# A change to a kernel

A Trainium2 kernel in raw Bass. Each change is traced through the code before it is run; then its result is given, and at the end why.

## The inputs

From the reference program:

~~~python
D_MODEL = 2048
BATCH = 1
SEQ = 256
DEPTH = 1
ATTN_WIDTH = D_MODEL // 2
ATTN_HEAD_DIM = 128
N_ATTN_HEADS = ATTN_WIDTH // ATTN_HEAD_DIM
SSM_WIDTH = D_MODEL - ATTN_WIDTH
SSM_HEAD_DIM = 64
N_SSM_HEADS = SSM_WIDTH // SSM_HEAD_DIM
N_SSM_GROUPS = 2
SSM_HEADS_PER_GROUP = N_SSM_HEADS // N_SSM_GROUPS
D_STATE = 128
SSM_CONV = 4
SSM_CHUNK = 256
SSM_CONV_CH = SSM_WIDTH + 2 * N_SSM_GROUPS * D_STATE
MOBA_BLOCK = 256
MOBA_TOPK = 3
MOBA_Q_CHUNK = 32
REL_BUCKETS = 32
REL_MAX_DIST = 128
FFN_DIM = 5632
FFN_CONV = 3
IN_COLS = 3 * ATTN_WIDTH + 2 * SSM_WIDTH + 2 * N_SSM_GROUPS * D_STATE + N_SSM_HEADS
EPS = 1e-6
GRID_W = 64
MEM_LEN = 256
NA_HEADS = 8
NA_HEAD_DIM = 128
NA_WIDTH = NA_HEADS * NA_HEAD_DIM
NA_ROWS_MAX = 8
NA_COLS = 16
MLA_HEADS = 8
MLA_Q_RANK = 512
MLA_KV_RANK = 256
MLA_NOPE_DIM = 128
MLA_ROPE_DIM = 64
MLA_V_DIM = 128
MLA_QK_DIM = MLA_NOPE_DIM + MLA_ROPE_DIM
MLA_WIDTH = MLA_HEADS * MLA_V_DIM
ROPE_THETA = 10000.0
Q_BLOCK = 128
X_HEADS = 4
def setup_inputs(seed=0):
    out = dict(first_inputs(seed))
    for name, value in second_inputs(seed + 1).items():
        if name != "x":
            out[name + "_2"] = value
    return out
def setup_inputs(seed=0):
    import zlib
    import numpy as np
    out = dict(_drawn_inputs(seed))
    spreads = {}
    factors = {'norm_mix_g': 2.761,
     'conv_ssm_b': 8.0,
     'd_skip': 4.111,
     'ssm_norm_g': 3.47,
     'norm_ffn_g': 3.278,
     'conv_ffn_b': 8.0,
     'ln_mix_2': 2.926,
     'q_norm_2': 8.0,
     'kv_norm_2': 4.916,
     'na_out_norm_2': 5.122,
     'mla_out_norm_2': 5.479,
     'ln_mem_2': 8.0,
     'mem_norm_2': 8.0,
     'ln_ffn_2': 5.037,
     'final_norm_2': 2.789}
    for name, (base, spread) in spreads.items():
        noise = np.random.default_rng([zlib.crc32(name.encode()), seed]).standard_normal(out[name].shape)
        drawn = base * np.exp(spread * noise) if base else spread * noise
        out[name] = __import__('jax').numpy.asarray(drawn.astype(out[name].dtype))
    for name, factor in factors.items():
        out[name] = (out[name] * factor).astype(out[name].dtype)
    return out
~~~

## The kernel

This version passes the check below. Parts that the changes do not touch are left out, as marked.

~~~python
from contextlib import ExitStack
import numpy as np
import concourse.bass as bass
from concourse import mybir
F32 = mybir.dt.float32
F32R = mybir.dt.float32r
I32 = mybir.dt.int32
ALU = mybir.AluOpType
ACT = mybir.ActivationFunctionType
AX_X = mybir.AxisListType.X
P = 128
D = 2048
# ... lines 13 to 17 left out
TILE = 2048
HALF = TILE // 2
RAW = 4
# ... lines 21 to 48 left out
ADA_AT, ADA_TURN, ADA_LAST, ADA_SEM = [], [], [], []
# ... lines 50 to 112 left out
def block_program(nc, stream, ada, xT, memT, vecs, consts, onehot, relb, rpb_dram, fin_row, out, rel_small,
                  rel_dram, k_dram, v_dram):
    ctx = ExitStack()
    with ctx:
        def sb(name, shape, dt=F32):
            return ctx.enter_context(nc.sbuf_tensor(name, shape, dt))
        def sem(name):
            return ctx.enter_context(nc.semaphore(name))
        raw = sb("raw", [P, RAW, TILE])
        w_hi = sb("w_hi", [P, SLOTS, HALF], F32R)
        w_lo = sb("w_lo", [P, SLOTS, HALF], F32R)
        res = sb("res", [P, 16, S])
        a_both = sb("a_both", [P, 16, 2, S], F32R)
        a_hi, a_lo = a_both[:, :, 0, :], a_both[:, :, 1, :]
        arena = sb("arena", [P, 15 * 1024])
        work = sb("work", [P, 4096])
        rstd = sb("rstd", [P, 3 * S])
        vec = sb("vec", [P, NVEC])
        con = sb("con", [P, NCONST])
        ones = sb("ones", [P, P])
        mod = sb("mod", [P, 6, 16])
        small = sb("small", [P, 64])
        stage_v = sb("stage_v", [P, 1024])
        dts = sb("dts", [P, 12, 32])
        def region(r, chunks=8, at=0):
            a = r * 2048 + at * S
            return arena[:, a:a + chunks * S].rearrange("p (c t) -> p c t", t=S)
        hidden = arena[:, 0:FC * S].rearrange("p (c t) -> p c t", t=S)
        ada_acc = arena[:, 11264:13312]
        gain_row = arena[:, 11264:13312].rearrange("p (q n) -> p q n", q=4)
        q_r, k_r = region(0), region(1)
        v_r = arena[:, 4096:6144].rearrange("p (t n) -> p t n", t=2)
        xs_r, z_r, bc_r = region(3), region(4), region(5, 4)
        ckv_r, qn_r, kn_r = region(3), region(4), region(5)
        v2_r = arena[:, 12288:14336].rearrange("p (t n) -> p t n", t=2)
        qx_r, kx_r = region(0, 16), region(2, 16)
        vx_r = arena[:, 8192:12288].rearrange("p (t n) -> p t n", t=2)
        tab_hot, tab_rel = arena[0:32, 6144:6656], arena[0:32, 6656:6664]
        sq = work[:, 0:2048].rearrange("p (r n) -> p r n", r=2)
        tmp = work[:, 2048:4096].rearrange("p (r n) -> p r n", r=2)
        bias = work[:, 0:1024].rearrange("p (r n) -> p r n", r=2)
        logit = work[:, 1024:2048].rearrange("p (r n) -> p r n", r=2)
        prob = work[:, 2048:3072].rearrange("p (r n) -> p r n", r=2)
        probT = work[:, 3072:4096].rearrange("p (r n) -> p r n", r=2)
        conv = work[:, 0:2048].rearrange("p (r c t) -> p r c t", r=2, t=S)
        mix_m = work[:, 768:1536].rearrange("p (r n) -> p r n", r=2)
        seg_in = work[:, 1536:2304].rearrange("p (r n) -> p r n", r=2)
        gram = work[:, 2304:3072].rearrange("p (g n) -> p g n", g=2)
        ps = ctx.enter_context(nc.psum_tensor("ps", [P, 8, 512], F32))
        tab_row = stage_v[0:8, 0:REL]
        dt_row = stage_v[0:16, REL:REL + S]
        def xtok(t, lo, n):
            half, at = lo // 512, lo % 512
            return stage_v[:, lo:lo + n] if t == 0 else v_r[:, half, 512 + at:512 + at + n]
        scratch = arena[:, 14336:15360]
        row_a, row_b, row_c = rstd[:, 0:S], rstd[:, S:2 * S], rstd[:, 2 * S:3 * S]
        def part(k):
            return stage_v[:, k * S:(k + 1) * S]
        def part2(k):
            return scratch[:, k * S:(k + 1) * S]
        fin_ln = small[:, 48:64]
        fin_sq, fin_v, fin_u, fin_y = small[:, 48:56], small[:, 56:58], small[:, 58:60], small[:, 60:62]
        def res_tok(q):
            return res[:, 4 * q:4 * q + 4, :].rearrange("p (t c) n -> p t (c n)", t=2)
        def turned_quad(q):
            return ps[:, 4 + 2 * (q % 2):6 + 2 * (q % 2), :]
        def tok(i, t):
            return small[:, 40 + 4 * i + t:41 + 4 * i + t]
        def over_chunks(row, n):
            return row.unsqueeze(1).broadcast_to([P, n, S])
        def sq2(k, n=4):
            return sq[:, k % 2, 0:n * S].rearrange("p (c t) -> p c t", t=S)
        def tmp_of(k):
            return tmp[:, k % 2, :].rearrange("p (c t) -> p c t", t=S)
        def head_gain(h):
            return col("na_g", h) if h < 8 else col("mla_g", h - 8)
        def x_out():
            return ps[:, 6:8, :].rearrange("p b (c t) -> p (b c) t", t=S)
        def ffn_pair(p):
            return work[:, 2048 + p % 4 * 512:2560 + p % 4 * 512].rearrange("p (c t) -> p c t", t=S)
        def early(k):
            return arena[:, 10240 + k * S:10240 + (k + 1) * S]
        def ada_part(p):
# ... lines 196 to 202 stand in the diff
        ada_landed = [sem(f"ada_landed{i}") for i in range(4)]
        hi_ready, lo_ready = sem("hi_ready"), sem("lo_ready")
        half_used = sem("half_used")
        evac = [sem("evac0"), sem("evac1")]
        evac_b = sem("evac_b")
        ones_ready = sem("ones_ready")
        ada_used, ada_summed, mod_ready = sem("ada_used"), sem("ada_summed"), sem("mod_ready")
        dve_step = sem("dve_step")
        acc_out, dts_ready, zsq_ready = sem("acc_out"), sem("dts_ready"), sem("zsq_ready")
        tmp_ready, ah_ready, al_ready = sem("tmp_ready"), sem("ah_ready"), sem("al_ready")
        hid_ready, hs_ready, hl_ready = sem("hid_ready"), sem("hs_ready"), sem("hl_ready")
        silu_ready = sem("silu_ready")
        scr_stored, rel_landed = sem("scr_stored"), sem("rel_landed")
        rel_ps, rel_row = sem("rel_ps"), sem("rel_row")
        bias_landed = [sem("bias_landed0"), sem("bias_landed1")]
        spill = [sem("spill0"), sem("spill1")]
        reload_done, y_scaled = sem("reload_done"), sem("y_scaled")
        s_ready, max_ready, exp_done, p_ready = (sem("s_ready"), sem("max_ready"),
                                                 sem("exp_done"), sem("p_ready"))
        pt_ready, pt_copied, o_ready, o_evac = (sem("pt_ready"), sem("pt_copied"),
                                                sem("o_ready"), sem("o_evac"))
        c_ready = sem("c_ready")
        dt_exp, dt_done = sem("dt_exp"), sem("dt_done")
        dt_copied, dt_turned = sem("dt_copied"), sem("dt_turned")
        xt_ready, xt_copied, gram_ready, gram_masked = (sem("xt_ready"), sem("xt_copied"),
                                                        sem("gram_ready"), sem("gram_masked"))
        seg_ready, seg_summed, decay_ready, m_ready, y_ready, y_done = (
            sem("seg_ready"), sem("seg_summed"), sem("decay_ready"), sem("m_ready"),
            sem("y_ready"), sem("y_done"))
        rot_ready, rot_done, win_added = sem("rot_ready"), sem("rot_done"), sem("win_added")
        out_ready, out_scaled, s_out = sem("out_ready"), sem("out_scaled"), sem("s_out")
        s_gain, rt_ready, rt_copied = sem("s_gain"), sem("rt_ready"), sem("rt_copied")
        last_y, fsq_ready, fin_ready = sem("last_y"), sem("fsq_ready"), sem("fin_ready")
        sq2_ready, sq2_done = sem("sq2_ready"), sem("sq2_done")
        r_ready, r_summed, row_ready = sem("r_ready"), sem("r_summed"), sem("row_ready")
        tok_ps, tok_ready = sem("tok_ps"), sem("tok_ready")
        last_res, last_sq = sem("last_res"), sem("last_sq")
        fs_ready, fh_ready, fl_ready = sem("fs_ready"), sem("fh_ready"), sem("fl_ready")
        xr_ready, mod_scaled = sem("xr_ready"), sem("mod_scaled")
        lc_ready, two_added = sem("lc_ready"), sem("two_added")
        fg_ready, hsq_ready, gs_ready = sem("fg_ready"), sem("hsq_ready"), sem("gs_ready")
        def col(name, i=0, n=1):
            return vec[:, V0[name] + i:V0[name] + i + n]
        def const(name, a=0, b=None):
            width = dict(CONST)[name]
            return con[:, C0[name] + a:C0[name] + (width if b is None else b)]
        def acc(G):
            return ps[:, 2 * (G % 2):2 * (G % 2) + 2, :].rearrange("p b (c t) -> p (b c) t", t=S)
        def acc_two(g):
            return ps[:, 4 * (g % 2):4 * (g % 2) + 4, :].rearrange("p c (a t) -> p c a t", t=S)
        def low_sums(g):
            return work[:, 2048 + g % 2 * 1024:3072 + g % 2 * 1024].rearrange("p (c t) -> p c t", t=S)
        def acc_tok(G):
            return ps[:, 2 * (G % 2):2 * (G % 2) + 2, :]
        def acc_b(c):
            return ps[:, 4 + 2 * c:6 + 2 * c, :].rearrange("p b (c t) -> p (b c) t", t=S)
        def ada_slot(n):
            at = ADA_AT[n] - 15360
            return arena[:, ADA_AT[n]:ADA_AT[n] + 1024] if at < 0 else work[:, 3072 + at:4096 + at]
        def head_out(u, chunks):
            if chunks == 1:
                return ps[:, 6 + u % 2:7 + u % 2, 0:S]
            return acc(u)[:, 0:chunks, :]
        def head_state(c):
            return ps[:, 4 + c % 2, 0:S]
        def raw_half(h):
            return raw[:, h // 2 % RAW, h % 2 * HALF:(h % 2 + 1) * HALF]
        block = ctx.enter_context(nc.Block())
# ... lines 271 to 280 stand in the diff
                if n == ADA_Z:
                    sp.wait_ge(sq2_done, 4)
                if ADA_AT[n] == 10240 and n < ADA_Q + 4:
                    sp.wait_ge(gram_ready, 2)
                if ADA_AT[n] == 15360 and n < ADA_Q + 4:
                    sp.wait_ge(al_ready, al_before("mix") + 4)
                if n == ADA_X:
                    sp.wait_ge(r_ready, NORM["mixs"])
                sp.dma_start(ada_slot(n), ada[n]).then_inc(ada_landed[ADA_SEM[n]], 16)
# ... lines 290 to 296 stand in the diff
            stream_tile(1, True)
            mem_quad(2)
            mem_quad(3)
            stream_tile(2, True)
            stream_tile(3, True)
            ada_row(0)
            ada_row(1)
            issued = 2
            for t in range(4, T0["up"]):
# ... lines 306 to 311 stand in the diff
                    q = t - 14
                    sp.dma_start(res[:, 4 * q:4 * q + 4, :], xT[:, 4 * q:4 * q + 4, :]).then_inc(s_res[q], 16)
                done = rows_by(max(2 * t - 9, -1))
                until = min(160, done + 4)
                for n in range(issued, until):
                    ada_row(n)
                issued = max(issued, until)
            for n in range(issued, 160):
                ada_row(n)
            for t in range(93, 101):
                stream_tile(t)
            with sp.Fori(0, 8) as g:
                for s in range(8):
                    stream_tile(101 + s, i=g, step=8)
                    if s % 2 == 0:
                        n = g * 4 + (160 + s // 2)
                        sp.wait_ge(ada_used, n - 1)
                        sp.dma_start(ada_slot(160 + s // 2 % 2), ada[n]).then_inc(ada_landed[s // 2 % 2], 16)
            def stream_tiles(a, b):
                turns = (b - a) // 4
                with sp.Fori(0, turns) as g:
                    for s in range(4):
                        stream_tile(a + s, i=g)
                for t in range(a + 4 * turns, b):
                    stream_tile(t)
            stream_tiles(165, T0["down"] + 6)
            stream_tiles(T0["down"] + 6, T0["win2"])
            for t in range(T0["win2"], T0["win2"] + 6):
                stream_tile(t)
            stream_tiles(T0["win2"] + 6, T0["gu"])
            for t in range(T0["gu"], T0["gu"] + 6):
                stream_tile(t)
            sp.wait_ge(o_ready, 28)
            sp.wait_ge(ada_summed, 6)
            sp.dma_start(gain_row, fin_row.rearrange("p (q n) -> p q n", q=4)).then_inc(s_gain, 16)
            stream_tiles(T0["gu"] + 6, TILES)
            def result(q, t):
                sp.dma_start(out[t * P:(t + 1) * P, 512 * q:512 * q + 512], res_tok(q)[:, t, :]).then_inc(s_out, 16)
            for k in range(4):
                sp.wait_ge(out_scaled, k + 1)
                result(k // 2, k % 2)
                sp.wait_ge(out_ready, k + 1)
                result(2 + k // 2, k % 2)
            sp.wait_ge(s_out, 128)
        @block.gpsimd
        def _(pool):
            pool.memset(ones[:, :], 1.0).then_inc(ones_ready, 1)
            def low_part(h, i=None):
                pool.wait_ge(hi_ready, h + 1 if i is None else i * 8 + (h + 1))
                pool.tensor_tensor(w_lo[:, h % SLOTS], raw_half(h), w_hi[:, h % SLOTS].bitcast(F32),
                                   ALU.subtract).then_inc(lo_ready, 1)
            with pool.Fori(0, TILES // 4) as i:
                for h in range(8):
                    low_part(h, i)
            for h in range(TILES // 4 * 8, 2 * TILES):
                low_part(h)
        @block.scalar
        def _(act):
# ... lines 370 to 380 stand in the diff
                         raw[:, tile_slot, (base % 2) * HALF:(base % 2 + 1) * HALF]).then_inc(hi_ready, 1)
            def his(base, n, h=None):
                for i in range(n):
                    hi(h, base + i)
            def group_done(halves):
                act.wait_ge(half_used, halves)
            def gained(dst, src, gain, n=4):
                for j in range(n):
                    ins = act.activation(dst[:, j, :], src[:, j, :], ACT.Copy, scale=gain(j))
                return ins
            def square2(k, src, n=4):
                if k >= 2:
                    act.wait_ge(sq2_done, k - 1)
                act.activation(sq2(k, n), src, ACT.Square).then_inc(sq2_ready, 1)
            def res_quad(q):
                return res[:, 4 * q:4 * q + 4, :]
            def operand(name, q, at, free):
                k = tmp_before(name) + q
                act.wait_ge(tmp_ready, k + 1)
                act.wait_ge(half_used, free)
                act.copy(a_hi[:, at:at + 4, :], tmp_of(k)).then_inc(ah_ready, 1)
            def load_bias(u, kind, h):
                slot = bias[:, u % 2, :]
                if kind == "moba":
                    for qt in range(2):
                        src = bass.AP(rel_dram.tensor, h * P * REL + S - 1 - P * qt, [[REL - 1, P], [1, S]])
                        act.dma_start(slot[:, qt * S:(qt + 1) * S], src).then_inc(bias_landed[u % 2], 16)
                else:
                    for qt in range(2):
                        for a in range(2):
                            off = (7 * h + 3 - 2 * qt - a) * GRID * NA_W + GRID - 1
                            src = bass.AP(rpb_dram.tensor, off,
                                          [[NA_W - 1, GRID], [GRID * NA_W, 4], [1, GRID]])
                            dst = slot[a * GRID:(a + 1) * GRID, qt * S:(qt + 1) * S]
                            act.dma_start(dst.rearrange("p (r c) -> p r c", c=GRID), src)\
                               .then_inc(bias_landed[u % 2], 16)
            def exp_head(u):
                act.wait_ge(max_ready, u + 1)
                src = logit[:, u % 2, :] if u < 16 else ps[:, 4 + u % 2, :]
                for qt in range(2):
                    ins = act.activation(prob[:, u % 2, qt * S:(qt + 1) * S], src[:, qt * S:(qt + 1) * S],
                                         ACT.Exp, bias=small[:, 4 * (u % 2) + qt:4 * (u % 2) + qt + 1],
                                         scale=1.0 if u < 16 else 192 ** -0.5,
                                         accum_out=small[:, 8 + 4 * (u % 2) + qt:9 + 4 * (u % 2) + qt])
                ins.then_inc(exp_done, 1)
                if u < 6:
                    load_bias(u + 2, "moba", u + 2)
                elif 8 <= u < 14:
                    load_bias(u + 2, "na", u + 2 - 8)
            def copies(u):
                act.wait_ge(pt_ready, u + 1)
                act.copy(probT[:, u % 2, :], ps[:, 6 + u % 2, :]).then_inc(pt_copied, 1)
            def head_operand(u, queries, at, gain, free):
                act.wait_ge(o_ready, u + 1)
                o = ps[:, 6 + u % 2, 0:S]
                act.activation(queries, o, ACT.Square).then_inc(hsq_ready, 1)
                act.wait_ge(half_used, free)
                act.activation(a_hi[:, at, :], o, ACT.Copy, scale=gain).then_inc(ah_ready, 1)
            act.dma_start(vec[:, :], vecs).then_inc(s_vec, 16)
            act.dma_start(tab_hot, onehot).then_inc(rel_landed, 16)
            act.dma_start(tab_rel, relb).then_inc(rel_landed, 16)
            act.wait_ge(s_vec, 16)
            act.activation(small[:, 16:32], col("c", 0, 16), ACT.Silu).then_inc(c_ready, 1)
            memory = region(0, 16)
            his(0, 1)
            for q in range(4):
                act.wait_ge(s_mem[q], 16)
                if q >= 2:
                    act.wait_ge(al_ready, q - 1)
                gained(tmp_of(q), memory[:, 4 * q:4 * q + 4, :], lambda j: col("mem_g", 4 * q + j)).then_inc(tmp_ready, 1)
                operand("mem", q, 4 * q, 0)
                his(1 + q, 1)
            square2(0, memory[:, 0:4, :])
            square2(1, memory[:, 4:8, :])
            act.dma_start(con[:, :], consts).then_inc(s_const, 16)
            def spill_out(g, dst):
                G = G0["xk"] + g
                act.wait_ge(evac[G % 2], G // 2 + 1)
                act.dma_start(dst, stage(g)).then_inc(spill[g % 2], 16)
            def half_out(hs):
# ... lines 461 to 653 left out
            def ffn_silu(par, G, i=None):
                act.wait_ge(evac[G % 2], G // 2 + 1 if i is None else i + (G // 2 + 1))
# ... lines 656 to 676 left out
            def second_sums(name, g, i=None):
                halves = H0[name] + 8 * g + 8
                act.wait_ge(half_used, halves if i is None else i * 16 + halves)
                taken = g - 1 if name == "up" else 22 + g - 3
                if taken > 0:
                    act.wait_ge(two_added, taken if i is None else i * 2 + taken)
# ... lines 683 to 866 left out
            def gate_silu(par, g, i=None):
                act.wait_ge(gs_ready, g + 1 if i is None else i * 2 + (g + 1))
# ... lines 869 to 883 left out
            def gate_two(g, i=None):
                h = None if i is None else i * 16
# ... lines 886 to 902 left out
            def fin2_square(q):
                if q < 3:
                    residual_ready("down2")(q)
                for t in range(2):
# ... lines 907 to 910 left out
                    at = 2048 + q % 2 * 1024 + 512 * t
                    act.activation(work[:, at:at + 512], res_tok(q)[:, t, :], ACT.Square,
# ... lines 913 to 925 left out
        def _(pe):
            def wait_half(h, i=None, step=0):
                pe.wait_ge(lo_ready, h + 1 if i is None else i * step + (h + 1))
            def half_T(h, out4, c0, first, last, chunks=4, inc=True):
                for k in range(2):
                    for f in range(chunks):
                        w = slice(k * 512 + f * P, k * 512 + (f + 1) * P)
                        o = out4[:, f, :]
                        pe.matmul(o, w_hi[:, h % SLOTS, w], a_hi[:, c0 + k, :], start=first and k == 0 and f % 2 == 0,
# ... lines 935 to 940 left out
            def half_two(h, g, c0, first, last):
                for k in range(2):
                    for f in range(4):
                        w = slice(k * 512 + f * P, k * 512 + (f + 1) * P)
                        o = acc_two(g)[:, f]
                        pe.matmul(o, w_hi[:, h % SLOTS, w], a_both[:, c0 + k], start=first and k == 0,
# ... lines 947 to 950 left out
            def group_two(name, g, i=None):
                G, h0 = G0[name] + g, H0[name] + 8 * g
                n = G // 2
                pe.wait_ge(evac[G % 2], n if i is None else i + n)
# ... lines 955 to 957 left out
            def half_N(h, out2, c0, first, last, width=512):
                for k in range(2):
                    for t in range(2):
                        w = slice(k * 512, k * 512 + width)
                        a = slice(t * P, (t + 1) * P)
                        pe.matmul(out2[:, t, 0:width], a_hi[:, c0 + k, a], w_hi[:, h % SLOTS, w],
                                  start=first and k == 0, stop=False, skip_group_check=True)
# ... lines 965 to 971 left out
            def group(kind, G, h0, al=None, i=None, chunks=4):
                n = G // 2
                pe.wait_ge(evac[G % 2], n if i is None else i + n) if (i is not None or n) else None
                for s in range(8):
                    wait_half(h0 + s, i, 16)
                    if al is not None and s % 2 == 0:
# ... lines 978 to 982 left out
            def groups(kind, name, a, b, al=None):
                G, h = G0[name], H0[name]
                if al is not None:
# ... lines 986 to 995 left out
            def half_of(kind, name, n, per=8, c0=0, al=None):
# ... lines 997 to 1001 left out
                if al is not None and s % 2 == 0:
# ... lines 1003 to 1007 left out
            def ada_sum(s, bank=7, at=0):
# ... lines 1009 to 1013 left out
                for c in range(16):
                    mm = pe.matmul(ps[:, bank, at + c:at + c + 1], ada_acc[:, c * P:(c + 1) * P], ones[:, 0:1],
# ... lines 1016 to 1034 left out
            for n in range(64):
# ... lines 1036 to 1039 left out
                if n == 40:
                    pe.wait_ge(s_const, 16)
# ... lines 1042 to 1058 left out
            for k in range(16):
                w = slice(k * 16, (k + 1) * 16)
# ... lines 1061 to 1145 left out
            def scores(u):
# ... lines 1147 to 1153 left out
                for qt in range(2):
                    o = ps[:, 4 + u % 2, qt * S:(qt + 1) * S]
                    a = slice(qt * P, (qt + 1) * P)
# ... lines 1157 to 1245 left out
            def down(name, hs0):
                G, base = G0[name], H0[name]
                outs_tok = [[acc_tok(G), acc_tok(G + 1)], [ps[:, 4:6, :], ps[:, 6:8, :]]]
                sets = [G % 2, (G + 1) % 2]
                def step(half, n, i, first, last):
                    par = n % 2
                    base_n = base + 4 * n
                    pe.wait_ge(hl_ready, hs0 + n + 1 if i is None else i * 2 + (hs0 + n + 1))
                    for s in range(4):
                        cg, kp = s // 2, s % 2
                        if first and kp == 0 and half == 0:
                            pe.wait_ge(evac[sets[cg]], (G + cg) // 2)
                        if first and s == 0 and half == 0 and name == "down":
                            pe.wait_ge(mod_ready, len(ADA_ORDER))
                        if first and kp == 0 and half == 1 and name == "down":
                            pe.wait_ge(evac[sets[cg]], (G + cg) // 2 + 1)
                        wait_half(base_n + s, i, 8)
                        if name == "down":
                            half_two(base_n + s, cg, par * 4 + 2 * kp, first and kp == 0, last and kp == 1)
                        else:
                            half_N(base_n + s, outs_tok[half][cg], par * 4 + 2 * kp, first and kp == 0,
                                   last and kp == 1)
                for half in range(2):
                    n0 = 11 * half
                    step(half, n0, None, True, False)
                    with pe.Fori(0, 5) as i:
                        step(half, n0 + 1, i, False, False)
                        step(half, n0 + 2, i, False, False)
# ... lines 1274 to 1404 left out
            def values_x(u):
# ... lines 1406 to 1411 left out
                for c in range(4):
                    for kt in range(2):
                        w = slice((4 * x + c) * P, (4 * x + c + 1) * P)
# ... lines 1415 to 1469 left out
        def _(dve):
# ... lines 1471 to 1474 left out
            def settle(extra=None):
                dve.wait_ge(dve_step, linked[0] if extra is None else extra + linked[0])
# ... lines 1477 to 1500 left out
            def ada_mod(s, bank=7, at=0):
                dve.wait_ge(ada_summed, s + 1)
                sl = ADA_ORDER[s]
                dve.tensor_tensor(mod[:, s, :], ps[:, bank, at:at + 16], col("b_ada", 16 * sl, 16), ALU.add)\
# ... lines 1505 to 1511 left out
            def root(v, u, y):
# ... lines 1513 to 1517 left out
                for _ in range(3):
# ... lines 1519 to 1537 left out
            def low(name, q, at, src):
                dve.wait_ge(ah_ready, al_before(name) + q + 1)
                dve.tensor_tensor(a_lo[:, at:at + 4, :], src, a_hi[:, at:at + 4, :].bitcast(F32),
                                  ALU.subtract).then_inc(al_ready, 1)
            def low_of_ring(name, q, at):
                low(name, q, at, tmp_of(tmp_before(name) + q))
# ... lines 1544 to 1593 left out
            def head_low(u, at, gain, n):
                dve.wait_ge(ah_ready, n)
                dve.scalar_tensor_tensor(out=a_lo[:, at, :], in0=ps[:, 6 + u % 2, 0:S], scalar=gain,
                                         in1=a_hi[:, at, :].bitcast(F32), op0=ALU.mult, op1=ALU.subtract)\
# ... lines 1598 to 1601 left out
            def residual(q, src, halves, signal, gate=None):
                dve.wait_ge(half_used, halves)
                r = res[:, 4 * q:4 * q + 4, :]
                if gate is None:
# ... lines 1606 to 1648 left out
            dve.wait_ge(s_vec, 16)
# ... lines 1650 to 1708 left out
            dve.wait_ge(s_const, 16)
# ... lines 1710 to 1887 left out
            def both_sums(g, n, i=None):
                dve.wait_ge(lc_ready, n + 1 if i is None else i * 2 + (n + 1))
                o = acc_two(g)[:, :, 0, :]
                dve.tensor_tensor(o, o, low_sums(g), ALU.add).then_inc(two_added, 1)
                dve.wait_ge(two_added, n + 1 if i is None else i * 2 + (n + 1))
            def up_conv(g, i=None, extra=None):
                G = G0["up"] + g
                both_sums(g, g, i)
                if g >= 2:
                    dve.wait_ge(hid_ready, g - 1 if i is None else i * 2 + (g - 1))
                def column(name, n, k):
                    if i is None:
# ... lines 1900 to 1903 left out
            def up_gate(g, i=None):
                base = 3 + g + 1
                dve.wait_ge(silu_ready, base if i is None else i * 2 + base)
                o = hidden[:, 2 * g:2 * g + 2, :] if i is None else hidden[:, bass.ds(i * 4 + 2 * g, 2), :]
# ... lines 1908 to 1925 left out
            def up_turn(g0, i=None):
                for g in range(g0, g0 + 2):
                    up_conv(g, i, None if i is None else i * PER_TURN)
# ... lines 1929 to 1944 left out
            def residual_row(q, src, halves, signal, count, row):
# ... lines 1946 to 1950 left out
                dve.wait_ge(signal, count)
# ... lines 1952 to 2155 left out
            def swiglu(g, i=None):
                G, base = G0["gu"] + g, 25 + g + 1
                dve.wait_ge(silu_ready, base if i is None else i * 2 + base)
                o = hidden[:, 2 * g:2 * g + 2, :] if i is None else hidden[:, bass.ds(i * 4 + 2 * g, 2), :]
# ... lines 2160 to 2211 left out
def _down_tiles(w):
    w = w.reshape(11, 4, P, 2, 2, 512)
    return w.transpose(3, 0, 4, 2, 1, 5).reshape(-1, P, TILE)
# ... lines 2215 to 2223 left out
    after = (p[:, None] > p[None, :]).astype(np.float32)
# ... lines 2225 to 2246 left out
def _layout(a):
    w_in = a["w_in"][0]
    dt = np.zeros((P, TILE), np.float32)
# ... lines 2250 to 2257 left out
    ukv = _tiles(ukv, 512, 2).reshape(2, 2, P, HALF).transpose(0, 2, 1, 3).reshape(2, P, TILE)
    up = a["w_up"][0]
    stream = np.concatenate([
# ... lines 2261 to 2284 left out
    vecs = np.concatenate([parts[n] for n, _ in VEC], axis=1)
# ... lines 2286 to 2288 left out
    return {"stream": stream, "ada": ada, "xT": turned(a["x"]), "memT": turned(a["mem_2"]), "vecs": vecs,
# ... lines 2290 to 2307 left out
~~~

## The check

Each version is built for the chip and then run in the instruction-level simulator with its race detector on. The run must end, and the outputs must be finite and agree with the reference within bounds. A version can fail by a data race, a semaphore race, a deadlock, NaN or inf, wrong values, a read of memory that it has not written, or a refusal by the build. The simulator fills memory that was never written with NaN and refuses most reads of bytes that still belong to an earlier tile.

## Change 1, to the kernel above

~~~diff
--- before.py
+++ after.py
@@ -196,7 +196,7 @@
             return ps[:, 4 + 2 * p:6 + 2 * p, :].rearrange("p b n -> p (b n)")
         def stage(g):
             return arena[:, 4096 + g % 2 * 1024:5120 + g % 2 * 1024]
-        s_const, s_vec, first_landed = sem("s_const"), sem("s_vec"), sem("first_landed")
+        s_const, s_vec = sem("s_const"), sem("s_vec")
         s_res = [sem(f"s_res{q}") for q in range(4)]
         s_mem = [sem(f"s_mem{q}") for q in range(4)]
         raw_landed = [sem(f"raw_landed{i}") for i in range(RAW)]
@@ -271,10 +271,13 @@
         @block.sync
         def _(sp):
             def stream_tile(t, first=False, i=None, step=4):
-                if not first:
-                    sp.wait_ge(lo_ready, 2 * t - 2 * RAW + 2 if i is None else i * 2 * step + (2 * t - 2 * RAW + 2))
-                sp.dma_start(raw[:, t % RAW], stream[t if i is None else i * step + t])\
-                  .then_inc(raw_landed[t % RAW], 16)
+                for k in range(2):
+                    if not first:
+                        n = 2 * t - 2 * RAW + 1 + k
+                        sp.wait_ge(lo_ready, n if i is None else i * 2 * step + n)
+                    at = slice(k * HALF, (k + 1) * HALF)
+                    sp.dma_start(raw[:, t % RAW, at], stream[t if i is None else i * step + t][:, at])\
+                      .then_inc(raw_landed[t % RAW], 16)
             def ada_row(n):
                 if ADA_LAST[n] is not None:
                     sp.wait_ge(ada_used, ADA_LAST[n] + 1)
@@ -290,7 +293,7 @@
             def mem_quad(q):
                 sp.dma_start(region(0, 16)[:, 4 * q:4 * q + 4, :], memT[:, 4 * q:4 * q + 4, :])\
                   .then_inc(s_mem[q], 16)
-            sp.dma_start(raw[:, 0, 0:HALF], stream[0][:, 0:HALF]).then_inc(first_landed, 16)
+            sp.dma_start(raw[:, 0, 0:HALF], stream[0][:, 0:HALF]).then_inc(raw_landed[0], 16)
             mem_quad(0)
             sp.dma_start(raw[:, 0, HALF:TILE], stream[0][:, HALF:TILE]).then_inc(raw_landed[0], 16)
             mem_quad(1)
@@ -306,6 +309,8 @@
                 if t == T0["dt"]:
                     sp.wait_ge(lo_ready, 2 * t - 2 * RAW + 2)
                     sp.dma_start(raw[:, t % RAW, 0:2 * P], stream[t][:, 0:2 * P]).then_inc(raw_landed[t % RAW], 16)
+                    sp.dma_start(raw[:, t % RAW, HALF:HALF + P], stream[t][:, HALF:HALF + P])\
+                      .then_inc(raw_landed[t % RAW], 16)
                 else:
                     stream_tile(t)
                 if 14 <= t < 18:
@@ -370,11 +375,8 @@
             def hi(h, base):
                 n = base if h is None else h + base
                 tile_slot = (base // 2) % 4
-                count = 16 * (base // 8 + 1)
-                if h is None and base == 0:
-                    act.wait_ge(first_landed, 16)
-                else:
-                    act.wait_ge(raw_landed[tile_slot], count if h is None else h * 2 + count)
+                count = 32 * (base // 8) + 16 * (base % 2 + 1)
+                act.wait_ge(raw_landed[tile_slot], count if h is None else h * 4 + count)
                 if h is not None or base >= SLOTS:
                     act.wait_ge(half_used, n - SLOTS + 1)
                 act.copy(w_hi[:, base % 4],
~~~

### Trace

1. The hunks, in order.
 - Hunk 1 drops the semaphore `first_landed`.
 - Hunk 2 turns `stream_tile`'s single 2048-column DMA into two DMAs of `HALF` = 1024 columns. Each has its own `lo_ready` wait, and both increment `raw_landed[t % RAW]` by 16.
 - Hunk 3 makes the first half of tile 0 increment `raw_landed[0]` instead of `first_landed`.
 - Hunk 4 adds a second DMA to the dt tile, into `raw[:, t % RAW, HALF:HALF + P]`, also on `raw_landed[t % RAW]`.
 - Hunk 5 changes `hi`: the count becomes `32 * (base // 8) + 16 * (base % 2 + 1)`, the loop scale becomes `h * 4`, and the special case for base 0 goes.

2. Does any printed line still use `first_landed`? Its printed uses were the declaration, the tile 0 DMA and the wait in `hi`, and the diff replaces all three. Parts of the kernel are left out, so a use there cannot be excluded, but no printed line shows one.

3. Do the totals of `raw_landed` add up? Slot 0 takes tile 0, then tile 4, then tile 8.
 - Tile 0 brings 16 + 16, so the value reaches 32. Base 0 waits for 16 and base 1 waits for 32.
 - Tile 4 holds bases 8 and 9. Their waits are 32 + 16 = 48 and 64, and the increments reach 64.
 - Base 10 belongs to tile 5 in slot 1. It waits for 48, and slot 1 has had 32 from tile 1 and gets 32 more.
 - In a loop `h` counts halves. Eight halves are four tiles, one per slot, so each slot gains 32 and `8 * 4` = 32.
 - The dt tile gives 16 + 16 through its two DMAs, so later tiles in that slot stay in step.

 The totals agree, and no shortfall that would hang a wait appears here.

4. Are the new buffer-release waits right? For t = 4, k = 0: n = 8 - 8 + 1 + 0 = 1, so the first half of slot 0 is overwritten once `lo_ready` is 1. That value means `low_part(0)` is done. Its instruction reads `raw_half(0)`, and it waited `hi_ready` 1, so `hi(0)` has read that half as well. For k = 1: n = 2, which covers half 1. For a middle tile, t = 48: n = 89 and 90, which release halves 88 and 89, and those are tile 44 in the same slot. In a `Fori` the term `i * 2 * step` advances by 8 halves for a step of 4 and by 16 for a step of 8. The write-after-read side closes on `pool.wait_ge(hi_ready, ...)` followed by `.then_inc(lo_ready, 1)`.

5. Are the new DMA operands legal? `raw[:, t % RAW, at]` is [128, 1024] fp32, and the source slice has the same shape. Both stay inside their tensors, as 1024 + 1024 = 2048. The plain copy is issued from the sync queue with no cast, which the Trainium skill's DMA page assigns to that path. Every column of a normal tile is still written.

6. Is the dt tile's extra DMA harmful? It waits on nothing of its own, but it follows `sp.wait_ge(lo_ready, 2 * t - 2 * RAW + 2)` on the same queue, which releases both halves of the slot's earlier tile. The source is columns 1024 to 1151 of the dt tile, and `dt = np.zeros((P, TILE), np.float32)` gives that tile a full width. The other columns keep an earlier tile's finite data. The lines that fill or use dt beyond that are left out. The destination is disjoint from columns 0 to 255, so the two DMAs do not collide.

7. Can the wait for the first half be met by anything except the first half's DMA? Tile 0 comes first. The sync queue issues:
 - `sp.dma_start(raw[:, 0, 0:HALF], ...).then_inc(raw_landed[0], 16)`
 - `mem_quad(0)`
 - `sp.dma_start(raw[:, 0, HALF:TILE], ...).then_inc(raw_landed[0], 16)`

 No wait stands between them, so both DMAs can be in flight. `his(0, 1)` on the scalar engine runs `hi(None, 0)`, whose wait is `raw_landed[0] >= 16`.

8. How do those 16 arrive? The Trainium skill's page on DMA states that a DMA's 16 is a count of engines that finish independently, and that two DMAs in flight on one semaphore can fill each other's count. These transfers have 128 partitions, so k = 16 on each side and every engine posts its own +1. If engine 3 is slow on the first DMA while engine 0 has finished its share of both, the value can reach 16 from 15 increments of the first DMA and 1 of the second. The `act.copy` of `raw[:, 0, 0:HALF]` would then read partitions that have not landed.

9. Does issuing on one queue restore the order? The same page says that completion is not FIFO per issuing engine and that nothing orders DMAs across the 16 engines. `mem_quad(0)` between the two DMAs uses `s_mem[0]` and makes nothing wait. The scalar engine's earlier waits, on `s_vec`, do not concern these DMAs either. The suspicion stands for tile 0. In the old text the first half had its own semaphore and base 1 waited for the other one, so each wait had exactly one DMA behind it.

10. Is tile 0 the only place? Tiles 1 to 3 go through `stream_tile(t, True)`, where `if not first` skips both waits. Both halves are issued back to back on `raw_landed[1]`, `[2]` and `[3]`, and `hi(None, 2)` waits for 16 with both in flight.

11. What of the steady state? Take t = 4. The half-1 DMA waits only for `lo_ready >= 2`, which concerns old half 1 of tile 0. It says nothing about whether the new half 0, issued after `lo_ready >= 1`, has landed. So the increments to 48 that `hi(None, 8)` waits for can come partly from half 1. For t = 48 the pair of waits is 89 and 90, and again neither depends on the landing of half 0 of tile 48. The pattern repeats to the last tile in every loop.

12. Is the even wait safe? A wait of 32 × m + 32 needs both DMAs whole, since the next tile's first DMA in that slot needs `lo_ready` from this tile's half 0. That half-0 DMA of tile t + 4 may be issued after `lo_ready >= 2t + 1`, which follows `hi` of half 0 of tile t but not of half 1. For tile 0: the first half of tile 4 may be issued once `low_part(0)` is done, while half 1 of tile 0 may still be in flight. Its increments can then help meet the wait of 32 for base 1. The even wait is mixed too.

13. Could the outcome be a deadlock? All the increments arrive and the totals match by step 3, so nothing stalls. Could it be only wrong values? The race detector is on, and the ambiguous wait exists on every schedule, since no edge separates the DMAs.

14. Weighing. The totals, the release counts, the shapes and the dt tile all close. The fault is in the sharing: the odd waits in `hi`, beginning with `raw_landed[0] >= 16`, can be met by increments of two unordered DMAs. The unordered read of `raw` is the consequence, and would show as a data race or stale values if the semaphore finding were not raised first. The forecast is a semaphore race, met at the first halves of the stream.

Verdict before the run: it fails with a semaphore race (chance of passing: 6 in 100).

### Result

The version failed with a semaphore race.

~~~text
SemaphoreRace: Activation (I-1472) waits for semaphore $110 raw_landed0 >= 16, which can be met by SP (I-52) (incremented it to 16) and also by SP (I-54) (incremented it to 32): on hardware the wait may pass after either.
~~~

## Trying a fix

Step 8 found this fault: `raw_landed0 >= 16` is the wait of `hi(None, 0)` (I-1472), while I-52 and I-54 are tile 0's two half DMAs. Steps 10 to 12 carry it to every slot, so each half of each slot needs its own semaphore.

~~~diff
--- before.py
+++ after.py
@@ -200,5 +200,5 @@
         s_res = [sem(f"s_res{q}") for q in range(4)]
         s_mem = [sem(f"s_mem{q}") for q in range(4)]
-        raw_landed = [sem(f"raw_landed{i}") for i in range(RAW)]
+        raw_landed = [sem(f"raw_landed{i}") for i in range(2 * RAW)]
         ada_landed = [sem(f"ada_landed{i}") for i in range(4)]
         hi_ready, lo_ready = sem("hi_ready"), sem("lo_ready")
@@ -278,5 +278,5 @@
                     at = slice(k * HALF, (k + 1) * HALF)
                     sp.dma_start(raw[:, t % RAW, at], stream[t if i is None else i * step + t][:, at])\
-                      .then_inc(raw_landed[t % RAW], 16)
+                      .then_inc(raw_landed[2 * (t % RAW) + k], 16)
             def ada_row(n):
                 if ADA_LAST[n] is not None:
@@ -296,5 +296,5 @@
             sp.dma_start(raw[:, 0, 0:HALF], stream[0][:, 0:HALF]).then_inc(raw_landed[0], 16)
             mem_quad(0)
-            sp.dma_start(raw[:, 0, HALF:TILE], stream[0][:, HALF:TILE]).then_inc(raw_landed[0], 16)
+            sp.dma_start(raw[:, 0, HALF:TILE], stream[0][:, HALF:TILE]).then_inc(raw_landed[1], 16)
             mem_quad(1)
             stream_tile(1, True)
@@ -309,7 +309,8 @@
                 if t == T0["dt"]:
                     sp.wait_ge(lo_ready, 2 * t - 2 * RAW + 2)
-                    sp.dma_start(raw[:, t % RAW, 0:2 * P], stream[t][:, 0:2 * P]).then_inc(raw_landed[t % RAW], 16)
+                    sp.dma_start(raw[:, t % RAW, 0:2 * P], stream[t][:, 0:2 * P])\
+                      .then_inc(raw_landed[2 * (t % RAW)], 16)
                     sp.dma_start(raw[:, t % RAW, HALF:HALF + P], stream[t][:, HALF:HALF + P])\
-                      .then_inc(raw_landed[t % RAW], 16)
+                      .then_inc(raw_landed[2 * (t % RAW) + 1], 16)
                 else:
                     stream_tile(t)
@@ -376,6 +377,6 @@
                 n = base if h is None else h + base
                 tile_slot = (base // 2) % 4
-                count = 32 * (base // 8) + 16 * (base % 2 + 1)
-                act.wait_ge(raw_landed[tile_slot], count if h is None else h * 4 + count)
+                count = 16 * (base // 8 + 1)
+                act.wait_ge(raw_landed[base % 8], count if h is None else h * 2 + count)
                 if h is not None or base >= SLOTS:
                     act.wait_ge(half_used, n - SLOTS + 1)
~~~

Each semaphore now gains 16 per eight halves, matching `h * 2`. The next DMA on it waits for `lo_ready` of the old half, which follows that half's `hi`, so its increment is ordered after the wait. Four more semaphores are needed; the printed list suggests they fit. The risks left are an unprinted use of `raw_landed` and a fault the first message hid, perhaps in the dt tile. Chance of passing: 88 in 100.

The patched version passed the check.

The run confirms that one semaphore per half, counted in 16s, ends the ambiguity, and that the added semaphores fit the build. It does not try the hunks apart; the patched version was not run on a chip. The patch cures the fault, adds no wait and keeps the split DMAs and their separate release waits; it gives up only four more semaphores. No printed DMA onto `raw_landed` is left unmended.

## Why change 1 failed

The deciding rule is on the Trainium skill's DMA page: a semaphore's 16 is a sum of increments from engines that finish independently, so a wait for a count shows that the DMAs it counts have landed only if every other increment of that semaphore comes after the wait or after those DMAs have landed. Before the change, one DMA filled each later tile, and its refill waited for `lo_ready` of both halves. A chip could be harmed: `act.copy` could read partitions that had not landed. The page reports such stale partitions on trn2.

The trace in hindsight. The forecast before the run was right, and steps 7 and 8 decided it. Step 12 opens with a false sentence, that a wait of 32 × m + 32 needs both DMAs whole, which the rest of that step overturns. Step 2 left open a use of `first_landed` in omitted lines; the patched version, which also lacks that name, was built and passed, so none stands in the way. The mixing that step 12 found, tile 4's first half helping to meet base 1's wait, is not in the message. The patched version does not have it, since the halves count apart and a refill's increment is ordered after the wait for the earlier landing. Steps 10 and 11 follow from the same rule, but the message does not name their waits.

To carry over. When one DMA is split into two that keep the same completion semaphore, check whether both can be in flight when a wait asks for only the first one's 16; if so the wait does not show that the first has landed, so count each in-flight piece on its own semaphore, wait for the sum of both, or order the second after that wait or after the first has landed.
